# Retuned layer schedule: weight residues summed by DMA for three projections, more plain FFN column tiles, regrouped PSUM use in attention and the final gate, simpler Pool/Vector port ordering

A Trainium2 kernel in Tile, reviewed for correctness before it was run.

## The reference

~~~python
import jax, jax.numpy as jnp
from jax import lax
import numpy as np
D_MODEL = 1024
BATCH = 1
SEQ = 512
DEPTH = 1
N_Q_HEADS = 16
N_KV_HEADS = 2
HEAD_DIM = 64
Q_PER_KV = N_Q_HEADS // N_KV_HEADS
WINDOW = 128
BLOCK = 128
ROPE_THETA = 500000.0
ROPE_DIM = HEAD_DIM // 4
ATTN_W = N_Q_HEADS * HEAD_DIM
KV_W = N_KV_HEADS * HEAD_DIM
CONV_CH = D_MODEL
CONV_WIDTH = 31
D_FF = 2816
PLE_DIM = 256
EPS = 1e-6
NEG_INF = -1e30
SPLIT_SIZES = (ATTN_W, KV_W, KV_W, 2 * CONV_CH, 2 * D_MODEL)
D_IN = sum(SPLIT_SIZES)
kernel_name = "hybrid_swa_sink_conformer_conv_macaron_ple"
def rmsnorm(x, g):
    xf = x.astype(jnp.float32)
    y = xf * lax.rsqrt(jnp.mean(xf * xf, axis=-1, keepdims=True) + EPS) * g.astype(jnp.float32)
    return y.astype(x.dtype)
def layernorm(x, g, b):
    xf = x.astype(jnp.float32)
    mu = jnp.mean(xf, axis=-1, keepdims=True)
    xc = xf - mu
    var = jnp.mean(xc * xc, axis=-1, keepdims=True)
    y = xc * lax.rsqrt(var + EPS) * g.astype(jnp.float32) + b.astype(jnp.float32)
    return y.astype(x.dtype)
def swiglu(h, w_gu, w_down):
    g, u = jnp.split(h @ w_gu, 2, axis=-1)
    return (jax.nn.silu(g) * u) @ w_down
def partial_rope(t, cos, sin):
    half = ROPE_DIM // 2
    t1 = t[..., :half]
    t2 = t[..., half:ROPE_DIM]
    rot = jnp.concatenate([t1 * cos - t2 * sin, t2 * cos + t1 * sin], axis=-1)
    return jnp.concatenate([rot.astype(t.dtype), t[..., ROPE_DIM:]], axis=-1)
def rope_tables(seq):
    inv_freq = ROPE_THETA ** (-jnp.arange(0, ROPE_DIM, 2, dtype=jnp.float32) / ROPE_DIM)
    ang = jnp.arange(seq, dtype=jnp.float32)[:, None] * inv_freq[None, :]
    return jnp.cos(ang)[None, :, None, :], jnp.sin(ang)[None, :, None, :]
def sliding_window_attention(q, k, v, sinks):
    B, S = q.shape[0], q.shape[1]
    nb = S // BLOCK
    qb = q.reshape(B, nb, BLOCK, N_KV_HEADS, Q_PER_KV, HEAD_DIM)
    def band(t):
        tb = t.reshape(B, nb, BLOCK, N_KV_HEADS, HEAD_DIM)
        prev = jnp.concatenate([jnp.zeros_like(tb[:, :1]), tb[:, :-1]], axis=1)
        return jnp.concatenate([prev, tb], axis=2)
    kb, vb = band(k), band(v)
    scale = HEAD_DIM ** -0.5
    s = jnp.einsum('bnqhgd,bnkhd->bnhgqk', qb, kb,
                   preferred_element_type=jnp.float32) * scale
    qi = jnp.arange(BLOCK)[:, None]
    kj = jnp.arange(2 * BLOCK)[None, :]
    delta = qi + BLOCK - kj
    kpos = jnp.arange(nb)[:, None, None] * BLOCK + kj[None] - BLOCK
    valid = (delta >= 0) & (delta < WINDOW) & (kpos >= 0)
    s = jnp.where(valid[None, :, None, None], s, NEG_INF)
    sink = sinks.astype(jnp.float32).reshape(N_KV_HEADS, Q_PER_KV)[None, None, :, :, None, None]
    m = jnp.maximum(jnp.max(s, axis=-1, keepdims=True), sink)
    pr = jnp.exp(s - m)
    denom = jnp.sum(pr, axis=-1, keepdims=True) + jnp.exp(sink - m)
    o = jnp.einsum('bnhgqk,bnkhd->bnqhgd', pr / denom, vb.astype(jnp.float32))
    return o.reshape(B, S, ATTN_W).astype(q.dtype)
def causal_depthwise_conv(u, w_dw, b_dw):
    up = jnp.pad(u, ((0, 0), (CONV_WIDTH - 1, 0), (0, 0)))
    y = lax.conv_general_dilated(up, w_dw[:, None, :], window_strides=(1,), padding='VALID',
                                 dimension_numbers=('NWC', 'WIO', 'NWC'),
                                 feature_group_count=CONV_CH)
    return y + b_dw
def setup_inputs(seed: int = 0) -> dict:
    key = jax.random.key(seed)
    ks = jax.random.split(key, 32)
    def nrm(k, shape, scale):
        return jax.random.normal(k, shape, jnp.float32) * scale
    def gain(k, shape):
        return 1.0 + 0.05 * jax.random.normal(k, shape, jnp.float32)
    L = DEPTH
    return {
        "x": nrm(ks[0], (BATCH, SEQ, D_MODEL), 1.0),
        "p": nrm(ks[1], (DEPTH, BATCH, SEQ, PLE_DIM), 1.0),
        "ffn1_norm": gain(ks[2], (L, D_MODEL)),
        "ffn1_wgu": nrm(ks[3], (L, D_MODEL, 2 * D_FF), D_MODEL ** -0.5),
        "ffn1_wdown": nrm(ks[4], (L, D_FF, D_MODEL), D_FF ** -0.5),
        "mix_norm": gain(ks[5], (L, D_MODEL)),
        "w_in": nrm(ks[6], (L, D_MODEL, D_IN), D_MODEL ** -0.5),
        "q_norm": gain(ks[7], (L, HEAD_DIM)),
        "k_norm": gain(ks[8], (L, HEAD_DIM)),
        "sinks": nrm(ks[9], (L, N_Q_HEADS), 0.5),
        "attn_proj": nrm(ks[10], (L, ATTN_W, D_MODEL), ATTN_W ** -0.5),
        "dw_w": nrm(ks[11], (L, CONV_WIDTH, CONV_CH), CONV_WIDTH ** -0.5),
        "dw_b": nrm(ks[12], (L, CONV_CH), 0.02),
        "conv_ln_g": gain(ks[13], (L, CONV_CH)),
        "conv_ln_b": nrm(ks[14], (L, CONV_CH), 0.02),
        "conv_proj": nrm(ks[15], (L, CONV_CH, D_MODEL), CONV_CH ** -0.5),
        "w_out": nrm(ks[16], (L, D_MODEL, D_MODEL), D_MODEL ** -0.5),
        "ffn2_norm": gain(ks[17], (L, D_MODEL)),
        "ffn2_wgu": nrm(ks[18], (L, D_MODEL, 2 * D_FF), D_MODEL ** -0.5),
        "ffn2_wdown": nrm(ks[19], (L, D_FF, D_MODEL), D_FF ** -0.5),
        "ple_proj": nrm(ks[20], (L, PLE_DIM, D_MODEL), PLE_DIM ** -0.5),
        "ple_norm": gain(ks[21], (L, D_MODEL)),
        "ple_gate_norm": gain(ks[22], (L, D_MODEL)),
        "ple_gate_w": nrm(ks[23], (L, D_MODEL, D_MODEL), D_MODEL ** -0.5),
    }
def reference(x, p, ffn1_norm, ffn1_wgu, ffn1_wdown, mix_norm, w_in, q_norm, k_norm, sinks,
              attn_proj, dw_w, dw_b, conv_ln_g, conv_ln_b, conv_proj, w_out,
              ffn2_norm, ffn2_wgu, ffn2_wdown, ple_proj, ple_norm, ple_gate_norm, ple_gate_w):
    B, S = x.shape[0], x.shape[1]
    cos, sin = rope_tables(S)
    offs = np.cumsum((0,) + SPLIT_SIZES)
    for i in range(DEPTH):
        x = x + 0.5 * swiglu(rmsnorm(x, ffn1_norm[i]), ffn1_wgu[i], ffn1_wdown[i])
        h = rmsnorm(x, mix_norm[i])
        z = h @ w_in[i]
        zq, zk, zv, zc, zg = [z[..., offs[j]:offs[j + 1]] for j in range(len(SPLIT_SIZES))]
        q = rmsnorm(zq.reshape(B, S, N_Q_HEADS, HEAD_DIM), q_norm[i])
        k = rmsnorm(zk.reshape(B, S, N_KV_HEADS, HEAD_DIM), k_norm[i])
        v = zv.reshape(B, S, N_KV_HEADS, HEAD_DIM)
        q = partial_rope(q, cos, sin)
        k = partial_rope(k, cos, sin)
        a = sliding_window_attention(q, k, v, sinks[i]) @ attn_proj[i]
        ca, cb = jnp.split(zc, 2, axis=-1)
        u = ca * jax.nn.sigmoid(cb)
        u = causal_depthwise_conv(u, dw_w[i], dw_b[i])
        c = jax.nn.silu(layernorm(u, conv_ln_g[i], conv_ln_b[i])) @ conv_proj[i]
        ga, gb = jnp.split(zg, 2, axis=-1)
        merged = jax.nn.sigmoid(ga) * a + jax.nn.sigmoid(gb) * c
        x = x + merged @ w_out[i]
        x = x + 0.5 * swiglu(rmsnorm(x, ffn2_norm[i]), ffn2_wgu[i], ffn2_wdown[i])
        e = rmsnorm(p[i] @ ple_proj[i], ple_norm[i])
        gate = jax.nn.sigmoid(rmsnorm(x, ple_gate_norm[i]) @ ple_gate_w[i])
        x = x + gate * e
    return x
_drawn_inputs = setup_inputs
def setup_inputs(seed=0):
    import zlib
    import numpy as np
    out = dict(_drawn_inputs(seed))
    spreads = {}
    factors = {'ffn1_norm': 2.785,
     'mix_norm': 2.999,
     'q_norm': 8.0,
     'k_norm': 8.0,
     'sinks': 59.437,
     'dw_b': 4.876,
     'conv_ln_g': 3.26,
     'conv_ln_b': 8.0,
     'ffn2_norm': 3.318,
     'ple_gate_norm': 53.808,
     'ple_norm': 8.0}
    for name, (base, spread) in spreads.items():
        noise = np.random.default_rng([zlib.crc32(name.encode()), seed]).standard_normal(out[name].shape)
        drawn = base * np.exp(spread * noise) if base else spread * noise
        out[name] = __import__('jax').numpy.asarray(drawn.astype(out[name].dtype))
    for name, factor in factors.items():
        out[name] = (out[name] * factor).astype(out[name].dtype)
    return out
~~~

## The kernel before

This version passed the check below.

Parts that the change does not touch are left out, as marked.

~~~python
import heapq
from bisect import insort
from collections import deque
from contextlib import contextmanager
import concourse.bass as bass
import concourse.tile as tile
from concourse import mybir
F32 = mybir.dt.float32
F32R = mybir.dt.float32r
I32 = mybir.dt.int32
AF = mybir.ActivationFunctionType
ALU = mybir.AluOpType
AX = mybir.AxisListType
P = 128
S = 512
NT = S // P
D = 1024
KD = D // P
FF = 2816
KF = FF // P
NH = 16
NKV = 2
HD = 64
NPAIR = NH // 2
W = 128
TAPS = 31
PAD = TAPS - 1
PLE = 256
KP = PLE // P
EPS = 1e-6
PIECE = 1024
ORDER = """
# ... lines 33 to 36 left out
POOLCH = (0, 2, 4)
WARM = 9
LEAD = {"hi": 16, "lo": 16, "raw": 24.0, "k": 24.0}
MARGIN = 0.0
LATE = 8.0
LEADS = {"zs": 24.0, "zt": 14.0}
CAPS = {"cz": 2, "ct": 4, "zs": 2, "zt": 2}
ADD_ISSUE, ADD_RATE = 0.9, 150e3
FLEX = ("wkv", "wq", "wzc", "wzg", "wap")
class VT:
    def __init__(self, name, shape, dtype, cls):
        self.name, self.shape, self.dtype, self.cls = name, tuple(shape), dtype, cls
        self.log = []
# ... lines 50 to 55 left out
_SHADOW, _REGION = {}, {}
# ... lines 57 to 100 left out
class V:
# ... lines 102 to 138 left out
    def shape(self):
        return self.region()[3]
    def free(self):
        n = 1
        for d in self.shape[1:]:
# ... lines 144 to 147 left out
class Dram:
    def __init__(self, key, ops=()):
        self.key, self.ops = key, ops
    def __getitem__(self, idx):
# ... lines 152 to 172 left out
SETS = {"Exp": "e", "Sigmoid": "s", "Silu": "s"}
class Program:
    def __init__(self):
        self.ops, self.groups, self.tiles = [], [], []
        self.cur = self.behind = None
        for name, eng in (("tensor", "PE"), ("vector", "DVE"), ("scalar", "ACT"), ("gpsimd", "POOL"), ("sync", "SP"), ("flex", "FLEX")):
            setattr(self, name, Engine(self, eng))
    def tile(self, name, shape, dtype, cls):
        vt = VT(name, shape, dtype, cls)
        self.tiles.append(vt)
        return V(vt)
    @contextmanager
    def group(self, name):
        was, self.cur = self.cur, Group(name)
        self.groups.append(self.cur)
# ... lines 188 to 238 left out
    def costs(self, op, eng=None):
# ... lines 240 to 286 left out
        elif eng == "POOL":
# ... lines 288 to 292 left out
            else:
                op.cost = 0.12 + n * 1.0e-3
        else:
            op.cost, op.lat = 0.47, 0.0
            v = (op.writes + op.reads)[0]
            op.dma = v.free() * v.shape[0] * 4 / 240e3
class Engine:
    def __init__(self, prog, name):
# ... lines 301 to 305 left out
ENGINES = ("PE", "DVE", "ACT", "POOL", "SP")
def deadlines(prog, when):
    end = max(when.values()) + 12.0
    gend = {}
    for g in prog.groups:
        gend[g] = when[g.ops[-1]] + g.ops[-1].cost
    for op in reversed(prog.ops):
        if op.eng == "PE":
            ls = when[op]
        else:
            ls = end
            for v in op.reads:
                if v.vt.cls == "ps" and not v.vt.name.startswith("cz"):
                    for o, w in op.preds.items():
                        if o.eng == "PE" and w:
                            ls = min(ls, gend[o.group] + (LATE if v.vt.late else 5.0))
        for s in op.succs:
            d = s.ls
            if s.preds[op] and not s.eng == op.eng == "PE":
                d -= op.lat + (1.8 + op.dma if op.dma else 0.0)
            ls = min(ls, d - op.cost)
        if op.outs and op.outs[0].cls in ("hi", "lo"):
            ls -= MARGIN
        op.ls = ls
WINDOW = 10
PLAIN = 4, 2
DOWNS = {8: [(0, 4)], 20: [(4, 8), (8, 11)]}
SPARE = 0, 1, 3, 6
def simulate(prog, slots):
    free = {c: deque(range(n)) for c, n in slots.items()}
    inuse = dict.fromkeys(CAPS, 0)
    ready = {e: [] for e in ENGINES}
    busy = dict.fromkeys(ENGINES, 0.0)
    hold = dict.fromkeys(ENGINES, 0.0)
    lock_dve = lock_pool = 0.0
    for op in prog.ops:
        op.npred = len(op.preds)
        op.eng = op.home
        op.start = op.end = None
        op.done = False
    for vt in prog.tiles:
        vt.slot = None
        vt.n = vt.left
    for g in prog.groups:
# ... lines 350 to 358 left out
    for op in prog.ops:
        if op.npred == 0:
            push(0.0, "ready", op)
        if op.outs and op.outs[0].after:
            push(op.outs[0].after, "wake")
    push(0.0, "wake")
    dma_free = 0.0
# ... lines 366 to 556 left out
    return max(op.end for op in prog.ops)
def passes(n, part):
    prog = record()
    def dense():
# ... lines 561 to 584 left out
SLOTS = {"a": 70, "raw": 4, "hi": 4, "lo": 4, "ps": 8, "k": 2, "x": 8, "c": 100000}
def record():
    nc = Program()
    def ps_tile(name):
        return nc.tile(name, [P, S], F32, "ps")
    def ftile(name):
        return nc.tile(name, [P, S], F32, "a")
    def rtile(name):
        return nc.tile(name, [P, S], F32R, "a")
    def small(name, n):
        return nc.tile(name, [P, n], F32, "c")
    ident = nc.tile("ident", [P, P], F32, "c")
    nc.vector.memset(ident, 0.0)
    nc.gpsimd.affine_select(
        ident, ident, pattern=[[-1, P]], compare_op=ALU.not_equal, fill=1.0, base=0, channel_multiplier=1
    )
    ones = nc.tile("ones", [P, P], F32, "c")
    nc.vector.memset(ones, 1.0)
    ones_r = nc.tile("ones_r", [P, P], F32R, "c")
    nc.vector.memset(ones_r.bitcast(F32), 1.0)
    mean_r = nc.tile("mean_r", [P, P], F32R, "c")
    nc.vector.memset(mean_r.bitcast(F32), 1.0 / D)
    def split_into(hi, lo, src, scale=None, eng=nc.vector):
        if scale is None:
            nc.scalar.activation(hi, src, AF.Copy)
            eng.tensor_tensor(lo, src, hi.bitcast(F32), op=ALU.subtract)
        else:
            nc.scalar.activation(hi, src, AF.Copy, scale=scale)
            nc.vector.scalar_tensor_tensor(
                lo, src, scale, hi.bitcast(F32), op0=ALU.mult, op1=ALU.subtract
            )
    def split(name, src, scale=None):
        hi, lo = rtile(f"{name}_h"), rtile(f"{name}_l")
        split_into(hi, lo, src, scale)
        return hi, lo
    def piece(key, i, n=PIECE, off=0, cuts=1):
        raw = nc.tile(f"raw_{key}{i}", [P, PIECE], F32, "raw")
        hi = nc.tile(f"whi_{key}{i}", [P, PIECE], F32R, "hi")
        lo = nc.tile(f"wlo_{key}{i}", [P, PIECE], F32R, "lo")
        for c in range(cuts):
            s = slice(c * n // cuts, (c + 1) * n // cuts)
            d = slice(off + s.start, off + s.stop)
            nc.sync.dma_start(raw[:, s], Dram(key)[i][:, d])
            split_into(hi[:, s], lo[:, s], raw[:, s], eng=nc.flex if key in FLEX else nc.vector)
        return hi, lo
    def mm3(ps, w, x, start, stop, first=1, skip=False):
        nc.tensor.matmul(ps, w[first], x[0], start=start, stop=False, skip_group_check=skip)
        nc.tensor.matmul(ps, w[1 - first], x[0], start=False, stop=False, skip_group_check=skip)
        nc.tensor.matmul(ps, w[0], x[1], start=False, stop=stop, skip_group_check=skip)
    def part(w, s):
        return w[0][:, s], w[1][:, s]
    def rsqrt(name, v, n, outs, h, b):
        y = small(f"{name}_y", n)
        nc.vector.tensor_single_scalar(
            h.bitcast(I32), v.bitcast(I32), 1, op=ALU.logical_shift_right
        )
        nc.vector.tensor_scalar(
            y.bitcast(I32), h.bitcast(I32), -1, 0x5F3759DF, op0=ALU.mult, op1=ALU.add
        )
        nc.vector.tensor_scalar(h, v, -0.5, None, op0=ALU.mult)
        for i in range(3):
            nc.vector.tensor_tensor(b, h, y, op=ALU.mult)
            nc.vector.tensor_tensor(b, b, y, op=ALU.mult)
            for o in outs if i == 2 else [y]:
                nc.vector.scalar_tensor_tensor(o, b, 1.5, y, op0=ALU.add, op1=ALU.mult)
    def colsum(name, accs):
        ps = ps_tile(f"{name}_cs")
        with nc.group(f"{name}_cs"):
            for t in range(NT):
                for i, acc in enumerate(accs):
                    nc.tensor.matmul(
                        ps[:, t : t + 1], acc[:, t * P : (t + 1) * P], ones[:, 0:1],
                        start=i == 0, stop=i == len(accs) - 1,
                    )
        return ps
    def mean_rstd(name, accs, n):
        ps = colsum(name, accs)
        v, r = ps[:, 8 : 8 + NT], ps[:, 16 : 16 + NT]
        nc.vector.tensor_scalar(v, ps[:, 0:NT], 1.0 / n, EPS, op0=ALU.mult, op1=ALU.add)
# ... lines 664 to 666 left out
    def spread(name, rr, raw=False):
        r, rs = rr
        rh = nc.tile(f"{name}_rh", [P, NT], F32R, "c")
# ... lines 670 to 674 left out
        for part, src in (("h", r), ("l", rl)):
            dg = nc.tile(f"{name}_dg{part}", [P, NT, P], F32R, "a")
# ... lines 677 to 686 left out
        if raw:
            return ps
        rb = ftile(f"{name}_rb")
        nc.scalar.copy(rb, ps)
        return rb
    def wide_rstd(name, acc):
        parts = split(f"{name}_a", acc)
        ps, b = ps_tile(f"{name}_mb"), ps_tile(f"{name}_nb")
        with nc.group(f"{name}_mb"):
            for i, part_ in enumerate(parts):
                nc.tensor.matmul(ps, mean_r, part_, start=i == 0, stop=i == 1)
        y = ftile(f"{name}_rb")
        nc.vector.tensor_scalar(y, ps, 1.0, EPS, op0=ALU.mult, op1=ALU.add)
        nc.vector.tensor_single_scalar(b.bitcast(I32), y.bitcast(I32), 1, op=ALU.logical_shift_right)
# ... lines 701 to 707 left out
    class SumSq:
        def __init__(self, name):
            self.name, self.accs, self.n = name, [], 0
        def add(self, v, on_act=False, accs=1):
            n = self.n
            to = ftile(f"{self.name}_sq{n}")
            if on_act:
                nc.scalar.activation(to, v, AF.Square)
            else:
                nc.gpsimd.tensor_tensor(to, v, v, op=ALU.mult)
            if n < accs:
                self.accs.append(to)
            else:
                acc = self.accs[n % accs]
                eng = nc.gpsimd if n % accs == 0 else nc.vector
                eng.tensor_tensor(acc, acc, to, op=ALU.add)
            self.n += 1
        def in_psum(self, v, last):
            n = self.n = self.n + 1
            to = ftile(f"{self.name}_sq{n}")
            nc.scalar.activation(to, v, AF.Square)
            if n == 1:
                self.run, self.one = ps_tile(f"{self.name}_acc"), to
            else:
                a = self.one if n == 2 else self.run
                nc.vector.tensor_tensor(to if n == last else self.run, a, to, op=ALU.add)
            if n == last:
                self.accs.append(to)
    warm = ps_tile("warm")
    with nc.group("warm"):
        for _ in range(WARM):
            nc.tensor.matmul(warm[:, 0:P], ones, ones, start=True, stop=True)
    g_all = nc.tile("g_all", [P, 8, KD], F32, "c")
    nc.scalar.dma_start(g_all, Dram("gains"))
    g_ffn1, g_mix, g_ffn2, g_gate, g_ple, dwb, lng, lnb = (g_all[:, i] for i in range(8))
    nc.scalar.activation(small("table", 1), ones[:, 0:1], AF.Silu)
    x, h = [], []
    ss = SumSq("n1")
    for k in range(KD):
        x.append(nc.tile(f"x{k}", [P, S], F32, "x"))
        nc.sync.dma_start(x[k], Dram("xT")[k])
        h.append(split(f"h1_{k}", x[k], g_ffn1[:, k : k + 1]))
    acc = ps_tile("n1_acc")
    for k in range(KD):
        sq = ftile(f"n1_sq{k}")
        sq.vt.after = 14.0
        nc.scalar.activation(sq, x[k], AF.Square)
        if k == KD - 1:
            ss.accs.append(sq)
        if k:
            nc.vector.tensor_tensor(sq if k == KD - 1 else acc, acc if k > 1 else last, sq, op=ALU.add)
        last = sq
    masks = nc.tile("masks", [P, W], F32, "c")
    nc.sync.dma_start(masks, Dram("masks"))
    cs = nc.tile("cs", [P, NT, 2, 16], F32, "a")
    nc.sync.dma_start(cs, Dram("cs"))
    gq, gk, sinks = (nc.tile(n, [P, w], F32, c) for n, w, c in (("gq", HD, "a"), ("gk", HD, "a"), ("sinks", NH, "c")))
# ... lines 765 to 769 left out
    dww = nc.tile("dww", [P, KD, TAPS], F32, "c")
    nc.sync.dma_start(dww, Dram("dww"))
    def table(name, g):
        tab = nc.tile(name, [P, NT, 2, 16], F32, "c")
# ... lines 774 to 784 left out
    HS = S // 2
    CH = 8
# ... lines 787 to 813 left out
    def unit(name, src, n, col, forms, first=None):
        A = {}
        for b, cls in ((11, "raw"), (12, "raw"), (21, "raw"), (22, "k")):
            A[b] = nc.tile(f"raw_{name}_{b}", [P, PIECE], F32, cls)[:, 0:n]
# ... lines 818 to 824 left out
        zs = [nc.tile(f"zs_{name}_{c}", [P, S], F32, "ps")[:, 0:half] for c in range(2)]
        for z, s in zip(zs, cuts):
            nc.vector.tensor_tensor(z, A[21][:, s], A[11][:, s], op=ALU.add)
        def pieces(f):
            return [nc.tile(f"w{p}_{name}_{f}", [P, PIECE], F32R, p)[:, 0:n] for p in ("hi", "lo")]
# ... lines 830 to 842 left out
        b1, b2 = ([ps_tile(f"{name}_{b}{m}")[:, lo_] for m in range(2)] for b in "ab")
        def times(m, f, w, to, start):
            with nc.group(f"{name}_p{f}_{m}"):
                for k, x_ in enumerate(forms[f]):
# ... lines 847 to 861 left out
    def ffn(tag, wgu, wdown, h, gain, ss, after, cuts, wide, plain, mid=None):
        rb = None
        ws, gu = {}, {}
        def products(i, ks):
            if i not in gu:
                gu[i] = ps_tile(f"{tag}_g{i}"), ps_tile(f"{tag}_u{i}")
# ... lines 868 to 904 left out
        def pair(i, T, hn):
# ... lines 906 to 912 left out
            for f, m, b1, b2 in at:
# ... lines 914 to 920 left out
                elif f == 7:
                    nc.vector.tensor_tensor(v[0][:, hi_], b1, v[0][:, hi_], op=ALU.add)
                    nc.vector.tensor_tensor(v[1][:, hi_], b2, v[1][:, hi_], op=ALU.add)
                    if m == 0:
                        nc.scalar.activation(g[0], g[0], AF.Silu)
                        nc.scalar.activation(g[1][:, hi_], g[1][:, hi_], AF.Silu, scale=-1.0)
                    else:
                        nc.vector.tensor_tensor(u[0], u[0], g[0], op=ALU.mult)
                        nc.vector.tensor_tensor(u[1][:, hi_], u[1][:, hi_], g[1][:, hi_], op=ALU.mult)
                elif m == 0:
                    nc.scalar.activation(g[1][:, lo_], b2, AF.Silu, scale=-1.0)
                else:
                    nc.vector.tensor_tensor(u[1][:, lo_], b2, g[1][:, lo_], op=ALU.mult)
            act_forms(i, u[0], u[1])
        def down(p0, p1, halves=(0, 1)):
            np = p1 - p0
            forms = {f: [acts[p][f] for p in range(p0, p1)] for f in range(1, 8)}
            for oo in halves:
                def src(b):
                    return Dram(wdown)[((p0 // 4) * 2 + oo) * 4 + 2 * (b // 10 - 1) + b % 10 - 1][:, 0 : 2 * np * P]
                at = unit(f"{wdown}{p0}_{oo}", src, 2 * np * P, lambda k, m: (m * np + k) * P, forms)
                for f, m, b1, b2 in at:
# ... lines 943 to 949 left out
                        after(o + (f == 4) * 4)
        first = None
        for k in range(KD):
            if k == (6 if cuts > 1 else 1):
                rp = spread(f"{tag}_n", mean_rstd(f"{tag}_n", ss.accs, D), True)
                rb = ftile(f"{tag}_n_rb")
                nc.scalar.copy(rb, rp)
            for i in range(2):
                products(i, [k])
                first = first or nc.groups[-1].ops[0]
        for i in range(plain):
            if i > 1:
                products(i, range(4))
                products(i, range(4, KD))
        T, hn = sums(tag, gain, rp)
        for i in range(plain):
            for ps in gu[i]:
                ps.vt.late = True
            gated(i)
        for i in range(plain, KF, 2):
            pair(i, T, hn)
            for d in DOWNS.get(i, ()):
                down(*d)
            if mid and i == 18:
                mid()
    def next_norm(tag, gain):
        h, ss = [None] * KD, SumSq(f"{tag}_ss")
        def after(o):
            h[o] = split(f"{tag}_h{o}", x[o], gain[:, o : o + 1])
            ss.in_psum(x[o], KD)
        return h, ss, after
    h2, ss2, after = next_norm("mix", g_mix)
    ffn("f1", "wgu1", "wd1", h, g_ffn1, ss, after, 4, False, PLAIN[0])
    def proj(tag, key, i, h, nk=KD):
        w = piece(key, i)
        ps = ps_tile(tag)
        with nc.group(tag):
            for k in range(nk):
                mm3(ps, part(w, slice(k * P, (k + 1) * P)), h[k], k == 0, k == nk - 1)
        return ps
    us, ys, pas = [None] * KD, [None] * KD, [None] * KD
    def conv_in(c):
        pas[c] = proj(f"ca{c}", "wzc", 2 * c, h2)
    def conv_gate(c):
        pb = proj(f"cb{c}", "wzc", 2 * c + 1, h2)
        sg = ftile(f"sg{c}")
        nc.vector.tensor_tensor(sg, pb, rb2, op=ALU.mult)
        nc.scalar.activation(sg, sg, AF.Sigmoid)
        nc.gpsimd.tensor_tensor(sg, sg, rb2, op=ALU.mult)
        us[c] = ftile(f"u{c}")
        nc.vector.tensor_tensor(us[c], pas[c], sg, op=ALU.mult)
        conv(c)
    def conv(c):
        u = us[c]
        ys[c] = ftile(f"y{c}")
        ext = c not in POOLCH
        y = nc.tile(f"cz{c}", [P, S], F32, "ps") if ext else ys[c]
# ... lines 1007 to 1009 left out
        for d in [*range(2, TAPS), 1] if ext else range(1, TAPS):
            wk = dww[:, c, PAD - d : TAPS - d]
            yd, ud = y[:, d:S], u[:, 0 : S - d]
            if not ext:
                t = ftile(f"ct{c}_{d}")[:, 0 : S - d]
                nc.scalar.activation(t, ud, AF.Copy, scale=wk)
                nc.gpsimd.tensor_tensor(yd, yd, t, op=ALU.add)
            elif d == 1:
                nc.vector.tensor_copy(ys[c][:, 0:1], y[:, 0:1])
                nc.vector.scalar_tensor_tensor(ys[c][:, d:S], ud, wk, yd, op0=ALU.mult, op1=ALU.add)
            else:
                nc.vector.scalar_tensor_tensor(yd, ud, wk, yd, op0=ALU.mult, op1=ALU.add)
    def heads_rsqrt(tag, zs, n, scale, psum):
        v = small(f"{tag}_v", NT * n)
        for t, z3 in enumerate(zs):
            sq = nc.tile(f"{tag}_sq{t}", [P, n, HD], F32, "a")
            nc.scalar.activation(sq, z3, AF.Square)
            nc.vector.reduce_sum(v[:, t * n : (t + 1) * n], sq, axis=AX.X)
        c = 1.0 / scale**2
        ps = ps_tile(f"{tag}_rs")
        v2 = ps[:, 0 : NT * n]
        nc.vector.tensor_scalar(v2, v, c / HD, c * EPS, op0=ALU.mult, op1=ALU.add)
        r = ps[:, 64 : 64 + NT * n] if psum else small(f"{tag}_r", NT * n)
        rsqrt(tag, v2, NT * n, [r], ps[:, 128 : 128 + NT * n], ps[:, 192 : 192 + NT * n])
        return [r[:, t * n : (t + 1) * n] for t in range(NT)]
    def rope(tag, z3, n, tab, t):
        w = nc.tile(f"{tag}_w", [P, n, 16], F32, "a")
        cos = tab[:, t, 0].unsqueeze(1).broadcast_to([P, n, 16])
        for d in (0, 8):
            sin = tab[:, t, 1, d : d + 8].unsqueeze(1).broadcast_to([P, n, 8])
            nc.gpsimd.tensor_tensor(w[:, :, d : d + 8], z3[:, :, 8 - d : 16 - d], sin, op=ALU.mult)
        nc.gpsimd.tensor_tensor(z3[:, :, 0:16], z3[:, :, 0:16], cos, op=ALU.mult)
        nc.gpsimd.tensor_tensor(z3[:, :, 0:16], z3[:, :, 0:16], w, op=ALU.add)
    def token_major(tag, key, i0, n_pieces, kper, n):
        per = S // n
        banks = [ps_tile(f"{tag}b{b}") for b in range(NT // per)]
        pss = [banks[t % len(banks)][:, (t // len(banks)) * n :][:, 0:n] for t in range(NT)]
        ws = [piece(key, i0 + i) for i in range(n_pieces)]
        with nc.group(tag):
            for t0 in range(0, NT, len(banks)):
                for i in range(n_pieces):
                    for kk in range(kper):
                        k = i * kper + kk
                        wk = part(ws[i], slice(kk * n, (kk + 1) * n))
                        for t in range(t0, t0 + len(banks)):
                            xk = part(h2[k], slice(t * P, (t + 1) * P))
                            mm3(pss[t], xk, wk, k == 0, k == KD - 1)
        return pss
    kT = [rtile(f"kT{p}") for p in "hl"]
    vd = [nc.tile(f"v{t}", [P, 2, NKV, 2, HD], F32R, "a") for t in range(NT)]
    vp, dv = [v[:, 0] for v in vd], [v[:, 1] for v in vd]
    vf = nc.tile("vf", [P, NT, NKV, HD], F32, "a")
    def keys_values():
        pss = token_major("kv", "wkv", 0, 2, 4, 2 * P)
        norm2()
        k3s = []
        for t in range(NT):
            z = nc.tile(f"zk{t}", [P, NKV, HD], F32, "a")
            p4 = pss[t].rearrange("p (b d) -> p b d", d=HD)
            r = r2k[:, t : t + 1]
            nc.scalar.activation(z, p4[:, 0:2], AF.Copy, scale=r)
            nc.scalar.activation(vf[:, t], p4[:, 2:4], AF.Copy, scale=r)
            for hh in range(NKV):
                split_into(vp[t][:, hh, hh], vp[t][:, hh, 1 - hh], p4[:, 2 + hh], scale=r)
            k3s.append(z)
        for t in range(NT - 1, 0, -1):
            nc.gpsimd.tensor_tensor(vf[:, t], vf[:, t], vf[:, t - 1], op=ALU.subtract)
            for hh in range(NKV):
                split_into(dv[t][:, hh, hh], dv[t][:, hh, 1 - hh], vf[:, t, hh], eng=nc.gpsimd)
        rk = heads_rsqrt("k", k3s, NKV, 1.0, True)
        for t, k3 in enumerate(k3s):
            nc.vector.tensor_tensor(k3, k3, rk[t].unsqueeze(2).broadcast_to([P, NKV, HD]), op=ALU.mult)
            rest = k3[:, :, 16:HD]
            nc.gpsimd.tensor_tensor(rest, rest, gqk.unsqueeze(1).broadcast_to([P, NKV, HD - 16]), op=ALU.mult)
            rope(f"k{t}", k3, NKV, kcs, t)
        pt = ps_tile("kTp")
        with nc.group("kT"):
            for t, k3 in enumerate(k3s):
                nc.tensor.transpose(pt[:, t * P : (t + 1) * P], k3.rearrange("p h d -> p (h d)"), ident)
        split_into(*kT, pt)
    zq, rq = {}, {}
    def queries(g):
        pss = token_major(f"q{g}", "wq", 4 * g, 4, 2, S)
        for t in range(NT):
            z = zq[g, t] = ftile(f"zq{g}_{t}")
            nc.scalar.activation(z, pss[t], AF.Copy, scale=r2k[:, t : t + 1])
        z3s = [zq[g, t].rearrange("p (h d) -> p h d", d=HD) for t in range(NT)]
        rq[g] = heads_rsqrt(f"q{g}", z3s, 8, HD**-0.5, False)
# ... lines 1098 to 1100 left out
    later = masks.unsqueeze(1).broadcast_to([P, 2, W])
    def scores(g, t):
        pt = ps_tile(f"qTp{g}_{t}")
        with nc.group(f"qT{g}_{t}"):
            for j in range(4):
                nc.tensor.transpose(pt[:, j * P : (j + 1) * P], zq[g, t][:, j * P : (j + 1) * P], ident)
        qT = split(f"qT{g}_{t}", pt)
        nb = 1 if t == 0 else 2
        t0 = t + 1 - nb
        s = [nc.tile(f"s{g}_{t}_{i}", [P, 2, 2, W], F32, "a") for i in range(2)]
        m = small(f"m{g}_{t}", 8)
        keys = slice(t0 * W, (t + 1) * W)
        for jp in range(2):
            banks = [ps_tile(f"sc{g}_{t}_{jp}{hh}") for hh in range(2)]
            bs = [b.rearrange("p (j c k) -> p j c k", j=2, c=2) for b in banks]
            with nc.group(f"sc{g}_{t}_{jp}"):
                for j in range(2):
                    cols = slice((2 * jp + j) * P, (2 * jp + j + 1) * P)
                    for n, (a, b) in enumerate(((1, 0), (0, 0), (0, 1))):
                        for hh in range(2):
                            r = slice(hh * HD, (hh + 1) * HD)
                            nc.tensor.matmul(bs[hh][:, j, 0:nb], qT[a][r, cols], kT[b][r, keys], start=n == 0, stop=n == 2)
            for hh in range(2):
                sj = s[jp][:, :, hh]
                if t == 0:
                    nc.vector.tensor_tensor(sj, bs[hh][:, :, 0], later, op=ALU.add)
                else:
                    nc.scalar.copy(sj, bs[hh][:, :, 1])
                    nc.vector.copy_predicated(sj, later.bitcast(I32), bs[hh][:, :, 0])
            mj = m[:, 4 * jp : 4 * jp + 4].rearrange("p (j h) -> p j h", h=2)
            nc.vector.tensor_reduce(mj, s[jp], axis=AX.X, op=ALU.max, negate=True)
        nc.vector.tensor_tensor(m, m, rq[g][t], op=ALU.mult)
        nc.vector.tensor_tensor(m, m, sinks_n[:, 8 * g : 8 * g + 8], op=ALU.min)
        state[g, t] = s, m
    def softmax(g, t):
        s, m = state[g, t]
        es, den = small(f"es{g}_{t}", 8), small(f"den{g}_{t}", 8)
        nc.gpsimd.tensor_tensor(es, sinks[:, 8 * g : 8 * g + 8], m, op=ALU.add)
        nc.scalar.activation(es, es, AF.Exp)
        sis = [s[i // 4][:, i // 2 % 2, i % 2] for i in range(8)]
        for i, si in enumerate(sis):
            v = slice(i, i + 1)
            nc.scalar.activation(si, si, AF.Exp, bias=m[:, v], scale=rq[g][t][:, v], accum_out=den[:, v])
        nc.gpsimd.tensor_tensor(den, den, es, op=ALU.add)
        nc.vector.reciprocal(den, den)
        for i, si in enumerate(sis):
            if i in (6, 7):
                nc.scalar.activation(si, si, AF.Copy, scale=den[:, i : i + 1])
            else:
                nc.gpsimd.tensor_scalar(si, si, den[:, i : i + 1], 1.0, op0=ALU.mult, op1=ALU.mult)
    oq = [[[rtile(f"oT{g}{j}{p}") for j in range(4)] for p in "hl"] for g in range(2)]
    def values(g, t):
        s, _ = state[g, t]
        parts = []
        for hh in range(2):
            pt = ps_tile(f"pT{g}_{t}_{hh}")
            with nc.group(f"pT{g}_{t}_{hh}"):
                for j in range(4):
                    nc.tensor.transpose(pt[:, j * P : (j + 1) * P], s[j // 2][:, j % 2, hh], ident)
# ... lines 1160 to 1211 left out
    def conv_norm():
        accs = [ftile("ln_acc0"), ftile("ln_acc1")]
        for p in range(2):
# ... lines 1215 to 1217 left out
            for c in chans[2:]:
                eng.tensor_tensor(accs[p], accs[p], ys[c], op=ALU.add)
        nc.gpsimd.tensor_tensor(accs[0], accs[0], accs[1], op=ALU.add)
        parts = split("ln_s", accs[0])
        mub = ps_tile("ln_mb")
        with nc.group("ln_mb"):
            for i, part_ in enumerate(parts):
                nc.tensor.matmul(mub, mean_r, part_, start=i == 0, stop=i == 1)
        ssl = SumSq("ln_v")
        for c in range(KD):
            nc.vector.tensor_tensor(ys[c], ys[c], mub, op=ALU.subtract)
            ssl.add(ys[c], on_act=True, accs=2)
        rbl = spread("ln_v", mean_rstd("ln_v", ssl.accs, D))
        for c in range(KD):
            nc.vector.tensor_tensor(ys[c], ys[c], rbl, op=ALU.mult)
            nc.scalar.activation(
                ys[c], ys[c], AF.Silu, bias=lnb[:, c : c + 1], scale=lng[:, c : c + 1]
            )
            cv.append(split(f"cv{c}", ys[c]))
    pin, es = [], []
    sse = SumSq("ple")
    def embedding(i):
        if not pin:
            for k in range(KP):
                t = ftile(f"pin{k}")
                nc.sync.dma_start(t, Dram("pT")[k])
                pin.append(split(f"pin{k}", t))
        w = piece("wple", i)
        for j in range(4):
            n = 4 * i + j
            ps = ps_tile(f"e{n}")
            with nc.group(f"e{n}"):
                for k in range(KP):
                    c = (j * KP + k) * P
                    mm3(ps, part(w, slice(c, c + P)), pin[k], k == 0, k == KP - 1)
            e = ftile(f"es{n}")
            nc.scalar.copy(e, ps)
            es.append(e)
            sse.add(ps, on_act=True)
        if len(es) == KD:
            rbe = spread("ple", mean_rstd("ple", sse.accs, D))
            for o in range(KD):
                nc.vector.scalar_tensor_tensor(
                    es[o], es[o], g_ple[:, o : o + 1], rbe, op0=ALU.mult, op1=ALU.mult
                )
    steps = {
        "e": embedding,
        "K": lambda n: keys_values(),
        "Q": queries,
        "a": conv_in,
        "b": conv_gate,
        "g": attn_gate,
        "p": attn_proj,
        "h": conv_out_gate,
        "L": lambda n: conv_norm(),
        "A": lambda n: scores(n // NT, n % NT),
        "E": lambda n: softmax(n // NT, n % NT),
# ... lines 1275 to 1279 left out
    for o in range(KD):
        pc = proj(f"cp{o}", "wcp", o, cv)
        nc.vector.tensor_tensor(sgb[o], pc, sgb[o], op=ALU.mult)
        nc.vector.tensor_tensor(mas[o], mas[o], sgb[o], op=ALU.add)
        mg.append(split(f"mg{o}", mas[o]))
    h3, ss3, after = next_norm("f2", g_ffn2)
    for o in range(KD):
        ps = proj(f"wo{o}", "wout", o, mg)
        nc.vector.tensor_tensor(x[o], ps, x[o], op=ALU.add)
        after(o)
    h4, ss4, after4 = next_norm("pg", g_gate)
    ffn("f2", "wgu2", "wd2", h3, g_ffn2, ss3, after4, 1, False, PLAIN[1], lambda: [embedding(i) for i in range(2)])
    rb4 = None
    for o in range(KD):
        ps = proj(f"pg{o}", "wgate", o, h4)
        if o == 0:
            rb4 = wide_rstd("pg", ss4.accs[0])
        gt = ftile(f"gt{o}")
        n = S // 2 if o == KD - 1 else S
        for c in range(0, S, n):
            v = slice(c, c + n)
            nc.vector.tensor_tensor(gt[:, v], ps[:, v], rb4[:, v], op=ALU.mult)
            nc.scalar.activation(gt[:, v], gt[:, v], AF.Sigmoid)
            nc.vector.tensor_tensor(gt[:, v], gt[:, v], es[o][:, v], op=ALU.mult)
            nc.vector.tensor_tensor(x[o][:, v], x[o][:, v], gt[:, v], op=ALU.add)
            nc.sync.dma_start(Dram("out")[o][:, v], x[o][:, v])
    return nc
def turns(prog):
    held, last, vec, free, busy = {}, {}, [], {}, 0.0
    for vt in prog.tiles:
        vt.ops = []
    for op in prog.ops:
        for vt in op.vts:
            vt.ops.append(op)
    for op in sorted(prog.ops, key=lambda o: (o.start, o.i)):
        ready = max((o.end for o in op.preds), default=0.0)
        for vt in op.outs:
            slot = vt.cls, vt.slot
            was = last.get(slot)
            if was is not vt:
                free[slot] = max((o.end for o in was.ops), default=0.0) if was else 0.0
                last[slot] = vt
            if vt.ops[0] is op:
                ready = max(ready, free[slot])
        if op.eng == "DVE" and op.lock:
            vec.append(op)
        if op.eng == "POOL":
            if op.lock and op.start > max(ready, busy) + 0.05:
                for o in reversed(vec[-40:]):
                    if o.start + o.cost <= op.start + 0.05:
                        if o.start + o.cost > max(ready, busy):
                            held[op] = o
                        break
            busy = op.start + op.cost
    return held
def hybrid_layer(tc, aps):
    nc = tc.nc
    prog, _ = plan()
    engines = {"PE": nc.tensor, "DVE": nc.vector, "ACT": nc.scalar, "POOL": nc.gpsimd, "SP": nc.sync}
    with (
        tc.tile_pool(name="sb", bufs=1) as sb,
        tc.tile_pool(name="few", bufs=1) as few,
        tc.tile_pool(name="psum", bufs=1, space=bass.MemoryType.PSUM) as psum,
        tc.manual_schedule(),
    ):
        def real(v):
            if isinstance(v, V):
                if v.vt.real is None:
                    pool = psum if v.vt.cls == "ps" else few if v.vt.cls == "c" else sb
                    v.vt.real = pool.tile(
                        list(v.vt.shape), v.vt.dtype, tag=f"{v.vt.cls}{v.vt.slot}", name=v.vt.name, bufs=1
                    )
                return v.real()
            if isinstance(v, Dram):
                return replay(aps[v.key], v.ops)
            return v
        made = {}
        held = turns(prog)
        sync = mybir.DependencyInfo(mybir.DependencyClass.Sync, mybir.DependencyReason.DATA)
        for op in sorted(prog.ops, key=lambda o: (o.start, o.i)):
            a = [real(v) for v in op.a]
            k = {n: real(v) for n, v in op.k.items()}
            made[op] = getattr(engines[op.eng], op.what)(*a, **k)
            if op in held:
                tc.add_manual_dep(made[op].ins, made[held[op]].ins.name, sync, reason="port")
def _layout(inputs):
    import numpy as np
    f = {k: np.asarray(v) for k, v in inputs.items()}
    def feat(v):
        return v.reshape(KD, P).T
# ... lines 1370 to 1438 left out
def kernel(**inputs):
# ... lines 1440 to 1444 left out
    aps = {
        k: nc.dram_tensor(f"in_{k}", v.shape, mybir.dt.from_np(v.dtype), kind="ExternalInput").ap()
        for k, v in arrays.items()
    }
    aps["out"] = nc.dram_tensor("out_T", (KD, P, S), F32, kind="ExternalOutput").ap()
# ... lines 1450 to 1455 left out
~~~

## The change

The change takes load off the Vector engine. For `wzc`, `wzg` and `wgate` the low part of each weight piece is formed by writing its negated rounded copy on the Scalar engine and adding the raw weights with an accumulating Pool DMA. It computes more FFN column tiles plainly, and starts the key/value and gate projections on the feature tiles that finish first. Each token block of the key/value projection gets its own bank, each score step becomes one PE group, and the last gate tile is split over two banks. The rule that makes locked Pool instructions follow Vector instructions is also simplified.

~~~diff
--- before.py
+++ after.py
@@ -326,10 +326,15 @@
             ls = min(ls, d - op.cost)
         if op.outs and op.outs[0].cls in ("hi", "lo"):
             ls -= MARGIN
         op.ls = ls
+SUMMED = dict(wzc=0, wzg=0, wgate=0)
 WINDOW = 10
-PLAIN = 4, 2
+WHOLE = True
+INSB = ()
+DONE = 0, 1, 4, 5, 2, 3, 6, 7
+CUT = 4
+PLAIN = 6, 4
 DOWNS = {8: [(0, 4)], 20: [(4, 8), (8, 11)]}
 SPARE = 0, 1, 3, 6
 def simulate(prog, slots):
     free = {c: deque(range(n)) for c, n in slots.items()}
@@ -617,8 +622,10 @@
         hi, lo = rtile(f"{name}_h"), rtile(f"{name}_l")
         split_into(hi, lo, src, scale)
         return hi, lo
     def piece(key, i, n=PIECE, off=0, cuts=1):
+        if key in SUMMED and i >= SUMMED[key]:
+            return residue(key, i)
         raw = nc.tile(f"raw_{key}{i}", [P, PIECE], F32, "raw")
         hi = nc.tile(f"whi_{key}{i}", [P, PIECE], F32R, "hi")
         lo = nc.tile(f"wlo_{key}{i}", [P, PIECE], F32R, "lo")
         for c in range(cuts):
@@ -626,8 +633,17 @@
             d = slice(off + s.start, off + s.stop)
             nc.sync.dma_start(raw[:, s], Dram(key)[i][:, d])
             split_into(hi[:, s], lo[:, s], raw[:, s], eng=nc.flex if key in FLEX else nc.vector)
         return hi, lo
+    def residue(key, i):
+        raw = nc.tile(f"raw_{key}{i}", [P, PIECE], F32, "raw")
+        hi = nc.tile(f"whi_{key}{i}", [P, PIECE], F32R, "hi")
+        rest = nc.tile(f"wlo_{key}{i}", [P, PIECE], F32R, "lo")
+        nc.sync.dma_start(raw, Dram(key)[i])
+        nc.scalar.activation(rest, raw, AF.Copy, scale=-1.0)
+        nc.scalar.activation(hi, raw, AF.Copy)
+        nc.gpsimd.dma_start(rest, raw, accum_op=ALU.add)
+        return hi, rest
     def mm3(ps, w, x, start, stop, first=1, skip=False):
         nc.tensor.matmul(ps, w[first], x[0], start=start, stop=False, skip_group_check=skip)
         nc.tensor.matmul(ps, w[1 - first], x[0], start=False, stop=False, skip_group_check=skip)
         nc.tensor.matmul(ps, w[0], x[1], start=False, stop=stop, skip_group_check=skip)
@@ -721,8 +737,16 @@
                 acc = self.accs[n % accs]
                 eng = nc.gpsimd if n % accs == 0 else nc.vector
                 eng.tensor_tensor(acc, acc, to, op=ALU.add)
             self.n += 1
+        def in_sbuf(self, v, last):
+            n = self.n = self.n + 1
+            to = ftile(f"{self.name}_sq{n}")
+            nc.scalar.activation(to, v, AF.Square)
+            if n == 1:
+                self.accs.append(to)
+            else:
+                nc.flex.tensor_tensor(self.accs[0], self.accs[0], to, op=ALU.add)
         def in_psum(self, v, last):
             n = self.n = self.n + 1
             to = ftile(f"{self.name}_sq{n}")
             nc.scalar.activation(to, v, AF.Square)
@@ -958,10 +982,10 @@
                 products(i, [k])
                 first = first or nc.groups[-1].ops[0]
         for i in range(plain):
             if i > 1:
-                products(i, range(4))
-                products(i, range(4, KD))
+                for k in range(0, KD, CUT):
+                    products(i, range(k, k + CUT))
         T, hn = sums(tag, gain, rp)
         for i in range(plain):
             for ps in gu[i]:
                 ps.vt.late = True
@@ -975,9 +999,9 @@
     def next_norm(tag, gain):
         h, ss = [None] * KD, SumSq(f"{tag}_ss")
         def after(o):
             h[o] = split(f"{tag}_h{o}", x[o], gain[:, o : o + 1])
-            ss.in_psum(x[o], KD)
+            (ss.in_sbuf if tag in INSB else ss.in_psum)(x[o], KD)
         return h, ss, after
     h2, ss2, after = next_norm("mix", g_mix)
     ffn("f1", "wgu1", "wd1", h, g_ffn1, ss, after, 4, False, PLAIN[0])
     def proj(tag, key, i, h, nk=KD):
@@ -986,8 +1010,29 @@
         with nc.group(tag):
             for k in range(nk):
                 mm3(ps, part(w, slice(k * P, (k + 1) * P)), h[k], k == 0, k == nk - 1)
         return ps
+    def halves(tag, key, i, h, cuts):
+        w = piece(key, i)
+        out = []
+        for c in range(cuts):
+            v = slice(c * S // cuts, (c + 1) * S // cuts)
+            out.append(ps_tile(f"{tag}_{c}"))
+            with nc.group(f"{tag}_{c}"):
+                for k in range(KD):
+                    mm3(out[c][:, v], part(w, slice(k * P, (k + 1) * P)), part(h[k], v), k == 0, k == KD - 1)
+        return out
+    def proj2(tag, key, os, h):
+        out = {}
+        for n in range(2):
+            for o in os:
+                if n == 0:
+                    out[o] = piece(key, o), ps_tile(f"{tag}{o}")
+                w, ps = out[o]
+                with nc.group(f"{tag}{o}_{n}"):
+                    for k in DONE[4 * n : 4 * n + 4]:
+                        mm3(ps, part(w, slice(k * P, (k + 1) * P)), h[k], k == DONE[0], k == DONE[-1])
+        return {o: ps for o, (w, ps) in out.items()}
     us, ys, pas = [None] * KD, [None] * KD, [None] * KD
     def conv_in(c):
         pas[c] = proj(f"ca{c}", "wzc", 2 * c, h2)
     def conv_gate(c):
@@ -1039,29 +1084,25 @@
             sin = tab[:, t, 1, d : d + 8].unsqueeze(1).broadcast_to([P, n, 8])
             nc.gpsimd.tensor_tensor(w[:, :, d : d + 8], z3[:, :, 8 - d : 16 - d], sin, op=ALU.mult)
         nc.gpsimd.tensor_tensor(z3[:, :, 0:16], z3[:, :, 0:16], cos, op=ALU.mult)
         nc.gpsimd.tensor_tensor(z3[:, :, 0:16], z3[:, :, 0:16], w, op=ALU.add)
-    def token_major(tag, key, i0, n_pieces, kper, n):
-        per = S // n
-        banks = [ps_tile(f"{tag}b{b}") for b in range(NT // per)]
-        pss = [banks[t % len(banks)][:, (t // len(banks)) * n :][:, 0:n] for t in range(NT)]
+    def token_major(tag, key, i0, n_pieces, kper, n, ks=range(KD)):
+        pss = [ps_tile(f"{tag}b{t}")[:, 0:n] for t in range(NT)]
         ws = [piece(key, i0 + i) for i in range(n_pieces)]
         with nc.group(tag):
-            for t0 in range(0, NT, len(banks)):
-                for i in range(n_pieces):
-                    for kk in range(kper):
-                        k = i * kper + kk
-                        wk = part(ws[i], slice(kk * n, (kk + 1) * n))
-                        for t in range(t0, t0 + len(banks)):
-                            xk = part(h2[k], slice(t * P, (t + 1) * P))
-                            mm3(pss[t], xk, wk, k == 0, k == KD - 1)
+            for k in ks:
+                i, kk = divmod(k, kper)
+                wk = part(ws[i], slice(kk * n, (kk + 1) * n))
+                for t in range(NT):
+                    xk = part(h2[k], slice(t * P, (t + 1) * P))
+                    mm3(pss[t], xk, wk, k == ks[0], k == ks[-1])
         return pss
     kT = [rtile(f"kT{p}") for p in "hl"]
     vd = [nc.tile(f"v{t}", [P, 2, NKV, 2, HD], F32R, "a") for t in range(NT)]
     vp, dv = [v[:, 0] for v in vd], [v[:, 1] for v in vd]
     vf = nc.tile("vf", [P, NT, NKV, HD], F32, "a")
     def keys_values():
-        pss = token_major("kv", "wkv", 0, 2, 4, 2 * P)
+        pss = token_major("kv", "wkv", 0, 2, 4, 2 * P, DONE)
         norm2()
         k3s = []
         for t in range(NT):
             z = nc.tile(f"zk{t}", [P, NKV, HD], F32, "a")
@@ -1109,18 +1150,26 @@
         t0 = t + 1 - nb
         s = [nc.tile(f"s{g}_{t}_{i}", [P, 2, 2, W], F32, "a") for i in range(2)]
         m = small(f"m{g}_{t}", 8)
         keys = slice(t0 * W, (t + 1) * W)
+        bss = []
         for jp in range(2):
             banks = [ps_tile(f"sc{g}_{t}_{jp}{hh}") for hh in range(2)]
             bs = [b.rearrange("p (j c k) -> p j c k", j=2, c=2) for b in banks]
-            with nc.group(f"sc{g}_{t}_{jp}"):
+            bss.append(bs)
+            if not (WHOLE and jp):
+                cm = nc.group(f"sc{g}_{t}_{jp}")
+                cm.__enter__()
+            if 1:
                 for j in range(2):
                     cols = slice((2 * jp + j) * P, (2 * jp + j + 1) * P)
                     for n, (a, b) in enumerate(((1, 0), (0, 0), (0, 1))):
                         for hh in range(2):
                             r = slice(hh * HD, (hh + 1) * HD)
                             nc.tensor.matmul(bs[hh][:, j, 0:nb], qT[a][r, cols], kT[b][r, keys], start=n == 0, stop=n == 2)
+            if not WHOLE or jp:
+                cm.__exit__(None, None, None)
+        for jp, bs in enumerate(bss):
             for hh in range(2):
                 sj = s[jp][:, :, hh]
                 if t == 0:
                     nc.vector.tensor_tensor(sj, bs[hh][:, :, 0], later, op=ALU.add)
@@ -1250,17 +1299,15 @@
                 for k in range(KP):
                     c = (j * KP + k) * P
                     mm3(ps, part(w, slice(c, c + P)), pin[k], k == 0, k == KP - 1)
             e = ftile(f"es{n}")
-            nc.scalar.copy(e, ps)
+            nc.scalar.activation(e, ps, AF.Copy, scale=g_ple[:, n : n + 1])
             es.append(e)
             sse.add(ps, on_act=True)
         if len(es) == KD:
             rbe = spread("ple", mean_rstd("ple", sse.accs, D))
             for o in range(KD):
-                nc.vector.scalar_tensor_tensor(
-                    es[o], es[o], g_ple[:, o : o + 1], rbe, op0=ALU.mult, op1=ALU.mult
-                )
+                nc.flex.tensor_tensor(es[o], es[o], rbe, op=ALU.mult)
     steps = {
         "e": embedding,
         "K": lambda n: keys_values(),
         "Q": queries,
@@ -1289,49 +1336,32 @@
         after(o)
     h4, ss4, after4 = next_norm("pg", g_gate)
     ffn("f2", "wgu2", "wd2", h3, g_ffn2, ss3, after4, 1, False, PLAIN[1], lambda: [embedding(i) for i in range(2)])
     rb4 = None
+    gates = proj2("pg", "wgate", (0, 1), h4)
     for o in range(KD):
-        ps = proj(f"pg{o}", "wgate", o, h4)
+        ps = [gates[o]] if o in gates else halves(f"pg{o}", "wgate", o, h4, 2 if o == KD - 1 else 1)
         if o == 0:
             rb4 = wide_rstd("pg", ss4.accs[0])
         gt = ftile(f"gt{o}")
-        n = S // 2 if o == KD - 1 else S
-        for c in range(0, S, n):
-            v = slice(c, c + n)
-            nc.vector.tensor_tensor(gt[:, v], ps[:, v], rb4[:, v], op=ALU.mult)
+        for i in range(len(ps)):
+            v = slice(i * S // len(ps), (i + 1) * S // len(ps))
+            nc.vector.tensor_tensor(gt[:, v], ps[i][:, v], rb4[:, v], op=ALU.mult)
             nc.scalar.activation(gt[:, v], gt[:, v], AF.Sigmoid)
             nc.vector.tensor_tensor(gt[:, v], gt[:, v], es[o][:, v], op=ALU.mult)
             nc.vector.tensor_tensor(x[o][:, v], x[o][:, v], gt[:, v], op=ALU.add)
             nc.sync.dma_start(Dram("out")[o][:, v], x[o][:, v])
     return nc
 def turns(prog):
-    held, last, vec, free, busy = {}, {}, [], {}, 0.0
-    for vt in prog.tiles:
-        vt.ops = []
-    for op in prog.ops:
-        for vt in op.vts:
-            vt.ops.append(op)
+    held, vec, seen = {}, [], -1
     for op in sorted(prog.ops, key=lambda o: (o.start, o.i)):
-        ready = max((o.end for o in op.preds), default=0.0)
-        for vt in op.outs:
-            slot = vt.cls, vt.slot
-            was = last.get(slot)
-            if was is not vt:
-                free[slot] = max((o.end for o in was.ops), default=0.0) if was else 0.0
-                last[slot] = vt
-            if vt.ops[0] is op:
-                ready = max(ready, free[slot])
         if op.eng == "DVE" and op.lock:
             vec.append(op)
-        if op.eng == "POOL":
-            if op.lock and op.start > max(ready, busy) + 0.05:
-                for o in reversed(vec[-40:]):
-                    if o.start + o.cost <= op.start + 0.05:
-                        if o.start + o.cost > max(ready, busy):
-                            held[op] = o
-                        break
-            busy = op.start + op.cost
+        if op.eng == "POOL" and op.lock:
+            for n in range(len(vec) - 1, seen, -1):
+                if vec[n].start + vec[n].cost <= op.start + 0.05:
+                    held[op], seen = vec[n], n
+                    break
     return held
 def hybrid_layer(tc, aps):
     nc = tc.nc
     prog, _ = plan()
~~~

## The check

The check is the build for the chip, then a run in the instruction-level simulator with its race detector on. The run must end, and the outputs must be finite and agree with the reference within bounds. The ways it can end:

A. it passes
B. a data race: two accesses to the same memory (SBUF, PSUM or DRAM) that nothing orders, a PSUM bank conflict among them
C. a semaphore race: a wait that different increments can meet, or an increment or clear that is not ordered with a wait and can change what the wait sees
D. deadlock or hang: instructions wait on each other for ever, whether the build finds the cycle, the simulator stops, or the run times out
E. NaN or inf turns up in an output or on the way
F. wrong values: finite, but they differ from the reference by more than the check allows
G. a read of memory that was never written or still holds another tile's data, or an access out of bounds
H. the build refuses the kernel: no space, an operand or instruction that the hardware rules do not allow, or a check of the builder such as low-precision accumulation
I. the chip stops the program with an error

## The review, before the run

**DMA residue (least trusted).** ACT writes `rest` with `scale=-1.0`, and the Pool queue then runs `nc.gpsimd.dma_start(rest, raw, accum_op=ALU.add)`.
- Rounding is symmetric, so `rest` holds -hi before the add and raw - hi after it. That is the old `lo`.
- Order: the DMA overwrites bytes that ACT wrote, and the matmuls read `rest` afterwards. Both are dependencies on one tile, so Tile emits the waits.
- `raw` keeps its slot until the DMA has read it. The second ACT instruction only reads `raw` and writes another tile.
- Legality: the source is F32 and the destination F32R. The Trainium skill's page "DMA: Bandwidth & Descriptors" ties both accumulate and cast to the Pool queue, which is the queue used. `ADD_ISSUE, ADD_RATE` were already in the passing version and `costs` is untouched, which suggests accumulating Pool DMAs were already in use. Whether one already had an F32R destination is not visible.
- Shape: `residue` ignores `n`, `off` and `cuts`. The visible callers for these keys use the defaults, and KD*P = 1024 = `PIECE`, so the tile is fully written.

**PLAIN = 6, 4.**
- Both values are even, so `range(plain, KF, 2)` still visits 8, 18 and 20.
- `down(0, 4)` after i = 8 needs pairs 0 to 3. With plain = 6 these are three plain pairs plus the pair at i = 6.
- Six plain tiles ask for 12 banks against 8. `gated(0)` and `gated(1)` need only their own banks and the norm's result, so banks 9 to 12 can follow their release.
- A cycle would need the norm's banks to wait for later products. `spread` is recorded at k = 6 or k = 1, before tiles 2 to 5.
- `CUT = 4` gives the same two ranges as before. The two FFNs already had different values, so the host layout must already cope with this parameter.

**token_major.**
- Four banks, each `[:, 0:n]`, with n = 256 or 512.
- `divmod(k, kper)` gives pieces 0 to 1 for kv and 0 to 3 for q.
- `DONE` is a permutation of 0 to 7; start and stop use its ends.
- Four kv banks plus the norm's few still fit in eight.

**scores.**
- The context manager is entered at jp = 0 and left after jp = 1.
- Four score banks plus the transpose bank make five.
- Within a bank, j = 0 finishes before j = 1 starts, so clearing the written bits loses no partial sum.

**proj2 and halves.**
- `proj2` leaves two accumulations open at once, in different banks. Each starts at k = 0 and stops at k = 7.
- The second half of the last tile writes columns 256:512 of its own bank, and only those are read. PE writing one half no longer shares a bank with DVE reading the other.

**Embedding.**
- The gain moves into the ACT copy as a `[P,1]` scale, and the remaining factor is `rbe`.
- `sse` still squares the unscaled `ps`, so the norm is unchanged.
- `nc.flex` may choose Pool. Both operands are in SBUF, because `spread` copies `rb` out of PSUM.

**turns.**
- `vec` holds only Vector instructions already visited in sorted order, so each manual dependency points to an instruction already emitted.
- Engine order, data dependencies, slot reuse and these waits all run forward in that one order, so they form no cycle.
- Skipping up to `seen` is sound because Pool has already waited for a later Vector instruction.

**Space.** `SLOTS` is unchanged, `INSB` is empty so `in_sbuf` never runs, and the change adds no class "c" tiles. The large classes take about 212 KiB per partition, as in the version that passed.

What remains open is the accumulate-with-F32R combination and slot exhaustion in the hidden part of `simulate`.

Chances: A 0.69, B 0.06, C 0.02, D 0.06, E 0.01, F 0.05, G 0.03, H 0.07, I 0.01.

Forecast: A

## The result

The version passed the check. It also gave the right result on a Trainium2 chip.

## An earlier try

An earlier version of this change gave wrong values:

~~~text
output 0 (1, 512, 1024): relative error 4.595e-01 (under 2e-2 is asked for); farthest at (0, 36, 15): 27.778547286987305 for -7.70933198928833
~~~

From that version to this one:

~~~diff
--- before.py
+++ after.py
@@ -998,27 +998,35 @@
                 mid()
     def next_norm(tag, gain):
         h, ss = [None] * KD, SumSq(f"{tag}_ss")
         def after(o):
             h[o] = split(f"{tag}_h{o}", x[o], gain[:, o : o + 1])
             (ss.in_sbuf if tag in INSB else ss.in_psum)(x[o], KD)
         return h, ss, after
     h2, ss2, after = next_norm("mix", g_mix)
     ffn("f1", "wgu1", "wd1", h, g_ffn1, ss, after, 4, False, PLAIN[0])
-    def proj(tag, key, i, h, nk=KD, cuts=1):
+    def proj(tag, key, i, h, nk=KD):
         w = piece(key, i)
         ps = ps_tile(tag)
+        with nc.group(tag):
+            for k in range(nk):
+                mm3(ps, part(w, slice(k * P, (k + 1) * P)), h[k], k == 0, k == nk - 1)
+        return ps
+    def halves(tag, key, i, h, cuts):
+        w = piece(key, i)
+        out = []
         for c in range(cuts):
             v = slice(c * S // cuts, (c + 1) * S // cuts)
+            out.append(ps_tile(f"{tag}_{c}"))
             with nc.group(f"{tag}_{c}"):
-                for k in range(nk):
-                    mm3(ps[:, v], part(w, slice(k * P, (k + 1) * P)), part(h[k], v), k == 0, k == nk - 1)
-        return ps
+                for k in range(KD):
+                    mm3(out[c][:, v], part(w, slice(k * P, (k + 1) * P)), part(h[k], v), k == 0, k == KD - 1)
+        return out
     def proj2(tag, key, os, h):
         out = {}
         for n in range(2):
             for o in os:
                 if n == 0:
                     out[o] = piece(key, o), ps_tile(f"{tag}{o}")
                 w, ps = out[o]
                 with nc.group(f"{tag}{o}_{n}"):
                     for k in DONE[4 * n : 4 * n + 4]:
@@ -1072,29 +1080,27 @@
     def rope(tag, z3, n, tab, t):
         w = nc.tile(f"{tag}_w", [P, n, 16], F32, "a")
         cos = tab[:, t, 0].unsqueeze(1).broadcast_to([P, n, 16])
         for d in (0, 8):
             sin = tab[:, t, 1, d : d + 8].unsqueeze(1).broadcast_to([P, n, 8])
             nc.gpsimd.tensor_tensor(w[:, :, d : d + 8], z3[:, :, 8 - d : 16 - d], sin, op=ALU.mult)
         nc.gpsimd.tensor_tensor(z3[:, :, 0:16], z3[:, :, 0:16], cos, op=ALU.mult)
         nc.gpsimd.tensor_tensor(z3[:, :, 0:16], z3[:, :, 0:16], w, op=ALU.add)
     def token_major(tag, key, i0, n_pieces, kper, n, ks=range(KD)):
-        per = S // n
-        banks = [ps_tile(f"{tag}b{b}") for b in range(NT // per)]
-        pss = [banks[t % len(banks)][:, (t // len(banks)) * n :][:, 0:n] for t in range(NT)]
+        pss = [ps_tile(f"{tag}b{t}")[:, 0:n] for t in range(NT)]
         ws = [piece(key, i0 + i) for i in range(n_pieces)]
         with nc.group(tag):
             for k in ks:
                 i, kk = divmod(k, kper)
                 wk = part(ws[i], slice(kk * n, (kk + 1) * n))
                 for t in range(NT):
                     xk = part(h2[k], slice(t * P, (t + 1) * P))
-                    mm3(pss[t], xk, wk, k == ks[0], k == ks[-1], skip=per > 1)
+                    mm3(pss[t], xk, wk, k == ks[0], k == ks[-1])
         return pss
     kT = [rtile(f"kT{p}") for p in "hl"]
     vd = [nc.tile(f"v{t}", [P, 2, NKV, 2, HD], F32R, "a") for t in range(NT)]
     vp, dv = [v[:, 0] for v in vd], [v[:, 1] for v in vd]
     vf = nc.tile("vf", [P, NT, NKV, HD], F32, "a")
     def keys_values():
         pss = token_major("kv", "wkv", 0, 2, 4, 2 * P, DONE)
         norm2()
         k3s = []
@@ -1327,26 +1333,25 @@
     for o in range(KD):
         ps = proj(f"wo{o}", "wout", o, mg)
         nc.vector.tensor_tensor(x[o], ps, x[o], op=ALU.add)
         after(o)
     h4, ss4, after4 = next_norm("pg", g_gate)
     ffn("f2", "wgu2", "wd2", h3, g_ffn2, ss3, after4, 1, False, PLAIN[1], lambda: [embedding(i) for i in range(2)])
     rb4 = None
     gates = proj2("pg", "wgate", (0, 1), h4)
     for o in range(KD):
-        ps = gates[o] if o in gates else proj(f"pg{o}", "wgate", o, h4, cuts=2 if o == KD - 1 else 1)
+        ps = [gates[o]] if o in gates else halves(f"pg{o}", "wgate", o, h4, 2 if o == KD - 1 else 1)
         if o == 0:
             rb4 = wide_rstd("pg", ss4.accs[0])
         gt = ftile(f"gt{o}")
-        n = S // 2 if o == KD - 1 else S
-        for c in range(0, S, n):
-            v = slice(c, c + n)
-            nc.vector.tensor_tensor(gt[:, v], ps[:, v], rb4[:, v], op=ALU.mult)
+        for i in range(len(ps)):
+            v = slice(i * S // len(ps), (i + 1) * S // len(ps))
+            nc.vector.tensor_tensor(gt[:, v], ps[i][:, v], rb4[:, v], op=ALU.mult)
             nc.scalar.activation(gt[:, v], gt[:, v], AF.Sigmoid)
             nc.vector.tensor_tensor(gt[:, v], gt[:, v], es[o][:, v], op=ALU.mult)
             nc.vector.tensor_tensor(x[o][:, v], x[o][:, v], gt[:, v], op=ALU.add)
             nc.sync.dma_start(Dram("out")[o][:, v], x[o][:, v])
     return nc
 def turns(prog):
     held, vec, seen = {}, [], -1
     for op in sorted(prog.ops, key=lambda o: (o.start, o.i)):
         if op.eng == "DVE" and op.lock:
~~~

## Why

**Key/value accumulation.** This is where the earlier try and this version differ in a way that explains the wrong values. For `wkv`, n is 256. The earlier try had `per` = 2 and two banks: blocks t = 0 and 2 shared bank 0, and blocks 1 and 3 shared bank 1. The feature loop `for k in ks:` was outside and `for t in range(NT):` inside.

At k = 0, block 0 starts its sum in columns 0:256. Block 2 then starts in columns 256:512 of the same bank. The Trainium skill, page "PSUM — Partial Sum Buffer", says a starting matmul clears the written bits of the whole 2 KiB bank on the quadrants it touches, while the data stays. At k = 1, block 0's first matmul has no start flag and finds its bits clear, so it overwrites. The k = 0 products of block 0 are lost, and block 1 loses its own to block 3 in the same way.

The reported element `(0, 36, 15)` is token 36, in block 0, which fits. The try also passed `skip=per > 1`, which by its name turned off the group check for that shared case.

This version allots `pss = [ps_tile(f"{tag}b{t}")[:, 0:n] for t in range(NT)]`. Each block has its own bank, so no other start can clear its bits, and the skip is gone. The version before the change also shared banks, but its outer `t0` loop finished blocks 0 and 1 before 2 and 3 began. Moving `k` outside made the bank count matter.

**Other open sums.** `proj2` leaves two sums open, and `ps_tile(f"{tag}{o}")` gives each its own bank. In `scores` two column ranges share a bank, but `for j in range(2):` stays outside the three `n` steps, so j = 0 is complete before j = 1 starts. On the chip, swapping those loops would lose sums in the same way (not run).

**Last gate tile.** `halves` now takes one bank per half. In the earlier try both halves shared a bank. As recorded, the first half's sum was complete before the second started, so the clearing alone loses nothing there. That change alone was not run.

**Weight residue.** ACT writes -hi into `rest`, and `nc.gpsimd.dma_start(rest, raw, accum_op=ALU.add)` adds `raw`. The loading DMA, both ACT instructions and the adding DMA take `raw`, `hi` and `rest` as whole tiles, so the dependencies ACT write, DMA update, matmul read follow from the tile accesses. The race detector reported nothing, and the build accepted the F32R destination. Without the ACT write first, the DMA would add to whatever the slot held (not run).

**Embedding.** `sse.add(ps, on_act=True)` squares the unscaled product. Only `e` carries `g_ple`, and `rbe` is an SBUF copy, so the `flex` multiply may run on Pool. Squaring the scaled `e` would change the norm (not run).

**Port waits.** `vec` holds only Vector instructions already visited in the order that `hybrid_layer` emits. Each manual wait therefore points backward.

**Not settled.** The two runs differ in both `token_major` and `halves`, and neither change was run alone. The bit rule points to the former, and the reported element is feature 15, in output tile 0, which the last gate tile does not write. Slot handling inside `simulate` and most of `ffn` are left out above. For those the pass is the evidence, including that `PLAIN = 6, 4` does not deadlock over the eight banks.

## On a chip

A simulator pass alone leaves open whether the accumulating DMA's read-modify-write of `rest` and the PSUM clearing behave the same on hardware. Here the reported chip run gave the right result, which closes that for the accesses this version makes on the inputs run; it has no open sums that share a bank, so it says nothing of the earlier try's clearing. Timing on the chip is not shown. This rests on the reported run and on the Trainium skill, page "DMA: Bandwidth & Descriptors", which says nothing holds an accumulate's destination between its read and its write.

## The review in hindsight

The forecast was right. The steps that carry it are the bank counts: "Four banks, each `[:, 0:n]`" for the key/value projection, and "in different banks" for `proj2`.

One gap is in the reasoning shown. The review put its least trust in the residue DMA, while the earlier try shows wrong values that the bit rule traces to `token_major`. There the review listed banks, piece indices and the permutation, but never said why one bank per block is needed. It applied the bit-clearing rule to `scores` ("clearing the written bits loses no partial sum") and not to the loop whose order the diff turns inside out.

The diff shows it: the `t0` loop, which finished one pair of blocks before the next, is removed in the same hunk as the shared-bank layout. The count of four banks was right; naming that pairing would have shown why it matters.

Two smaller steps were asserted. "Rounding is symmetric" has no source above, though both runs on the finished version are consistent with it, as far as the check's bounds show. The space count of about 212 KiB leaned on the earlier pass, as the review said, since the count alone exceeds the roughly 208 KiB that the SBUF page gives as usable.

## What to carry to other kernels

When a change moves the contraction loop outside the loop over output blocks, list which blocks share a PSUM bank and a quadrant. Several sums are then open at once, and each start clears the bits of the whole bank on the quadrants it writes, so an earlier block's next matmul there overwrites its partial sum without an error from the chip. Where each sum has a start of its own, check that the open sums share no bank and quadrant, or that one is finished, in the order in which the PE runs them, before the next starts. Treat a skipped group check as a place to do this count by hand.
